# A change to a kernel

A Trainium2 kernel in raw Bass. Each change is traced through the code before it is run; then its result is given, and at the end why.

## The inputs

From the reference program:

~~~python
D_MODEL = 1024
BATCH = 1
SEQ = 1024
DEPTH = 1
N_MIXERS = 2
N_META = 16
CHUNK = 64
FRONT_PAD = CHUNK - N_META
MLSTM_HEADS = 4
MLSTM_DQK = 128
MLSTM_DV = 256
GLA_HEADS = 4
GLA_DK = 128
GLA_DV = 256
GLA_GATE_RANK = 16
GLA_TAU = 16.0
N_GROUPS = 4
EXPERTS_PER_GROUP = 8
N_EXPERTS = N_GROUPS * EXPERTS_PER_GROUP
TOP_K = 2
D_EXPERT = 512
MOE_BLOCK = 128
DEEPNORM_ALPHA = (2.0 * DEPTH) ** 0.25
DEEPNORM_BETA = (8.0 * DEPTH) ** -0.25
LN_EPS = 1e-5
NEG = -1e30
kernel_name = "hybrid_mlstm_gla_hier_moe_deepnorm"
~~~

The reference program's inputs, by name, type and shape:

~~~text
x: float32 [1, 1024, 1024]
meta_tokens: float32 [16, 1024]
l0_w_in: float32 [1024, 3080]
l0_b_gates: float32 [8]
l0_head_norm_w: float32 [1024]
l0_w_out: float32 [1024, 1024]
l0_ln1_g: float32 [1024]
l0_ln1_b: float32 [1024]
l0_w_group: float32 [1024, 4]
l0_b_group: float32 [4]
l0_w_router: float32 [1024, 32]
l0_b_router: float32 [32]
l0_w_gate: float32 [32, 1024, 512]
l0_w_up: float32 [32, 1024, 512]
l0_w_down: float32 [32, 512, 1024]
l0_ln2_g: float32 [1024]
l0_ln2_b: float32 [1024]
l1_w_in: float32 [1024, 3088]
l1_w_gate_up: float32 [16, 512]
l1_b_gate: float32 [512]
l1_head_norm_w: float32 [1024]
l1_w_out: float32 [1024, 1024]
l1_ln1_g: float32 [1024]
l1_ln1_b: float32 [1024]
l1_w_group: float32 [1024, 4]
l1_b_group: float32 [4]
l1_w_router: float32 [1024, 32]
l1_b_router: float32 [32]
l1_w_gate: float32 [32, 1024, 512]
l1_w_up: float32 [32, 1024, 512]
l1_w_down: float32 [32, 512, 1024]
l1_ln2_g: float32 [1024]
l1_ln2_b: float32 [1024]
~~~

## The kernel

This version passes the check below. Parts that the changes do not touch are left out, as marked.

~~~python
import concourse.bass as bass
from concourse import mybir
F32 = mybir.dt.float32
F32R = mybir.dt.float32r
BF16 = mybir.dt.bfloat16
I32 = mybir.dt.int32
U32 = mybir.dt.uint32
ALU = mybir.AluOpType
ACT = mybir.ActivationFunctionType
AX = mybir.AxisListType.X
P = 128
D = 1024
KC = D // P
NMETA = 16
T = 1024
NT = T // P
# ... lines 17 to 20 left out
DV = 256
QSCALE = DQ ** -0.5
ALPHA = 2.0 ** 0.25
EPS = 1e-5
NEG = -1e30
GROUPS = 4
PER_GROUP = 8
NE = 32
# ... lines 29 to 33 left out
ITEMS = NE + EXTRA
# ... lines 35 to 37 left out
K_TILES = ((0, 3), (3, 6), (6, 8))
# ... lines 39 to 53 left out
def build(nc, hcat, w_in, b_gates, head_norm_w, w_out, ln1_g, ln1_b, w_group, b_group, w_router,
# ... lines 55 to 60 left out
    ys = nc.dram_tensor("expert_rows", (2 * T, D), F32).ap()
# ... lines 62 to 64 left out
    offsets = {}
    def at(name, shape, dt=F32):
        n = 1
        for s in shape[1:]:
            n *= s
        t = nc.alloc_sbuf_tensor_at(name, list(shape), dt, offset=cursor[0])
        offsets[name] = cursor[0]
        cursor[0] += (n * (2 if dt == BF16 else 4) + 31) // 32 * 32
        assert cursor[0] <= nc.sbuf_usable_end, (name, cursor[0])
        return t
    ident = at("ident", [P, P])
    identb = at("identb", [P, P], BF16)
    maskb = at("maskb", [P, P], BF16)
# ... lines 78 to 84 stand in the diff
    hnw = at("hnw", [P, KC])
    wg_raw = at("wg_raw", [P, KC, 2 * H])
# ... lines 87 to 106 left out
    lst = at("lst", [P, 2, 6])
# ... lines 108 to 111 left out
    r_iota = at("r_iota", [P, P])
# ... lines 113 to 119 left out
    wts = at("wts", [P, NT, 2])
    fsum = at("fsum", [P, NT, 2])
    fneg = at("fneg", [P, NT])
    fsq = at("fsq", [P, NT])
    fvar = at("fvar", [P, NT])
    frs = at("frs", [P, NT])
    ftmp = at("ftmp", [P, NT])
# ... lines 127 to 157 left out
    vext = [at(f"vext{i}", [P, H, DV + 1]) for i in range(2)]
# ... lines 159 to 171 left out
    r_kn = at("r_kn", [P, 4, NT, 2])
    r_eq = at("r_eq", [P, NT, 2, EXTRA], BF16)
    def over(t, name, shape, dt=F32):
        return nc.alloc_sbuf_tensor_at(name, list(shape), dt, offset=offsets[t])
# ... lines 176 to 188 left out
    xg = [at(f"xg{i}", [P, D]) for i in range(2)]
# ... lines 190 to 195 left out
    yt = [at(f"yt{i}", [P, D]) for i in range(2)]
    tix = [at(f"tix{i}", [P, 1], I32) for i in range(2)]
    dix = [at(f"dix{i}", [P, 1], I32) for i in range(2)]
# ... lines 199 to 218 left out
    r_g4 = at("r_g4", [P, NT, GROUPS])
    r_s = at("r_s", [P, 4, NT])
    cursor[0] = offsets["qsT"]
# ... lines 222 to 225 left out
    assert cursor[0] <= offsets["r_kn"]
    cursor[0] = offsets["qsT"]
    r_ohrx = at("r_ohrx", [P, NT, 2, P], BF16)
    cursor[0] = offsets["qsT"]
    r_pr = at("r_pr", [P, NT, 2, NE], BF16)
    r_c8 = at("r_c8", [P, NT, 2, 8])
    assert cursor[0] <= offsets["r_kn"]
    hh = [over(("raw1", "whi0")[n // 4], f"hh{n}", [P, 4, D])[:, n % 4, :] for n in range(NT)]
# ... lines 234 to 242 stand in the diff
    N_BANK = (4, 5)
    U_BANK = (6, 7)
    Z_BANK = (0, 1, 4, 5)
    LIST_COLS = slice(0, NE)
    RANK_COLS = slice(64, 64 + NE)
    COUNT_COLS = slice(128, 128 + NE)
    CC_COLS = slice(384, 384 + NL)
    S = {}
# ... lines 251 to 259 left out
    e_lo = [sem(f"e_lo{k}") for k in range(3)]
# ... lines 261 to 267 left out
    tix_ready = [sem(f"tix_ready{s}") for s in range(2)]
    dix_ready = [sem(f"dix_ready{s}") for s in range(2)]
    scattered = [sem(f"scattered{s}") for s in range(2)]
    rows_landed = [sem(f"rows_landed{n}") for n in range(NT)]
    names = """wg_in small_in xm_landed ln1_in consts xT_mm x_hi x_lo wg_hi wg_lo wo_hi wo_lo grow_mm grow_cp
        gtok_mm g_cols g_logs b_mm aT_mm m_rows mb_mm g_arg gate_exp
        wi_arg wi_exp cm_split wi_split cm_in wi_in hi_done lo_done unit_mm unit_cp
        v_mm v_cp ones_ready kx_mm ks_done ksm_done e_mm ew_done s_mm sw_done b_row_mm qs_done n_mm num_done
        u_mm c_done rs_done nn_done gated_done ot_mm o_hi o_lo y_mm z_done h1_done h1_scale h1_mm ht_mm ht_cp lg_mm lg_done
# ... lines 277 to 283 stand in the diff
    down_w = w_down.rearrange("e (p k) n -> e p (k n)", k=FC)
# ... lines 285 to 300 left out
    def _(sp):
# ... lines 302 to 348 left out
        def load_expert(j, e, k, parts=range(2)):
            src = (gate_w, up_w, down_w)[k]
            for p in parts:
                wait(sp, e_lo[k], j * 2 + (p - 1))
                half = src[e, :, halves(p)] if isinstance(e, int) else src[bass.ds(e, 1), :, halves(p)].rearrange("e p n -> p (e n)")
# ... lines 354 to 362 left out
        sp.dma_start(wgr[:, :, 0:GROUPS], w_group.rearrange("(p k) n -> p k n", k=KC)).then_inc(N["ln1_in"], 16)
# ... lines 364 to 369 stand in the diff
            sp.wait_ge(stored[s], units_stored(s, UNITS - 1))
# ... lines 371 to 374 left out
        for c in range(2, NT):
            load_qk(c)
            load_o(c)
            if c == 5:
                sp.wait_ge(N["cc_out"], 16)
                sp.dma_start(cgb[:].rearrange("p a n -> p (a n)"), cc_dram.rearrange("(o a) n -> o (a n)", o=1).to_broadcast([P, 2 * NL])).then_inc(N["cc_in"], 16)
# ... lines 381 to 401 left out
        pairs_m1 = sp.value_load(npm1[0:1, 0:1], min_val=NE // 2 - 1, max_val=ITEMS // 2 - 1)
        def expert_of(j):
            return sp.value_load(eidx[0:1, bass.ds(j, 1)], min_val=0, max_val=NE - 1)
        with sp.Fori(3, pairs_m1) as i:
# ... lines 406 to 411 left out
        j = pairs_m1 * 2 + 1
# ... lines 413 to 415 left out
        sp.wait_ge(N["g_mm"], pairs_m1 * 4 + 4)
        sp.dma_start(g2, vec(ln2_g, P)).then_inc(N["ln2_in"], 16)
# ... lines 418 to 431 stand in the diff
            sp.wait_ge(N["f_out"], n + 1)
            sp.dma_start(out[n * P:(n + 1) * P, :], yy[n][:, 0, :]).then_inc(N["out_stored"], 16)
        for q in range(2):
            sp.wait_ge(N["f_out"], NT + q)
            c = slice(q * 512, (q + 1) * 512)
            sp.dma_start(out[T - P:T, c], yy[NT - 1][:, 0, c]).then_inc(N["out_stored"], 16)
        sp.wait_ge(N["out_stored"], 16 * (NT + 1))
    @block.gpsimd
    def _(pool):
        g = nc.gpsimd
        g.memset(ident[:], 0.0)
# ... lines 443 to 450 left out
        g.affine_select(out=ident[:], in_=ident[:], compare_op=ALU.not_equal, fill=1.0, base=0, pattern=[[-1, P]], channel_multiplier=1).then_inc(N["consts"], 1)
# ... lines 452 to 455 left out
        g.affine_select(out=selpos[:], in_=selpos[:], compare_op=ALU.not_equal, fill=1.0, base=0, pattern=[[-1, H], [0, P]], channel_multiplier=1)
# ... lines 457 to 463 stand in the diff
        g.iota(r_thr[:].bitcast(I32), [[P, 8]], base=P, channel_multiplier=0)
        pool.drain()
        g.tensor_copy(r_iota[:], r_iota[:].bitcast(I32))
        g.tensor_copy(r_val0[:], r_val0[:].bitcast(I32))
        g.tensor_copy(r_val1[:], r_val1[:].bitcast(I32))
        g.tensor_copy(r_thr[:], r_thr[:].bitcast(I32)).then_inc(N["consts"], 1)
        def store(u):
# ... lines 471 to 475 left out
            else:
                t0, t1 = ((0, 4), (4, 8))[a] if kind == "q" else K_TILES[a]
                dst = qk_rows[t0:t1, 0 if kind == "q" else 1, :, b, :].rearrange("n d t -> d n t")
                pool.dma_start(dst, stage[s][:, 0:(t1 - t0) * P].rearrange("d (n t) -> d n t", t=P)).then_inc(stored[s], 16)
# ... lines 480 to 483 left out
        pool.wait_ge(N["lo_done"], lo_count(4))
# ... lines 485 to 497 stand in the diff
                g.tensor_copy(rows, tokrow[:, bass.ds(j, 1)]).then_inc(tix_ready[b], 2)
                pool.wait_ge(N["xgT_mm"], (j - 1) * 2)
                pool.wait_ge(tix_ready[b], j - b + 2)
                pool.sem_inc(N["pool_passed"], 1)
            g.indirect_dma_start(xg[b][:], None, h1_dram[0:T, :], bass.IndirectOffsetOnAxis(rows.bitcast(U32), 0),
                                 bounds_check=last_token, oob_is_err=False).then_inc(gathered[b], 16)
        def scatter(j, b):
            jj = slice(j, j + 1) if isinstance(j, int) else bass.ds(j, 1)
            wait(pool, scattered[b], (j - b) * 8)
            g.tensor_copy(dix[b][:], dstrow[:, jj]).then_inc(dix_ready[b], 2)
            wait(pool, N["y_cp"], j * 2 + 2)
            wait(pool, dix_ready[b], j - b + 2)
            pool.sem_inc(N["pool_passed"], 1)
            g.indirect_dma_start(ys[0:2 * T, :], bass.IndirectOffsetOnAxis(dix[b][:].bitcast(U32), 0), yt[b][:], None,
# ... lines 512 to 523 stand in the diff
        pool.wait_ge(N["routed_n"], 1)
        pool.wait_ge(N["routed_x"], 1)
        pairs_m2 = pool.value_load(npm1[0:1, 2:3], min_val=NE // 2 - 2, max_val=ITEMS // 2 - 2)
        with pool.Fori(STATIC // 2, pairs_m2) as i:
            for b in range(2):
                scatter(i * 2 + b, b)
                gather(i * 2 + (4 + b), b)
        for j in range(4):
            scatter(pairs_m2 * 2 + j, j % 2)
    @block.scalar
    def _(act):
        a = nc.scalar
        def hi_count_part(g, part):
            act.wait_ge(raw_landed[g % 2], 16 * (g // 2 + g % 2))
            c = halves(part)
            a.activation(whi[g % 2][:, c], raw[g % 2][:, c], ACT.Copy).then_inc(N["hi_done"], 1)
# ... lines 540 to 542 left out
        def hi_first(part):
            act.wait_ge(first_landed[part], 16)
            c = slice(part * 1024, (part + 1) * 1024)
            a.activation(whi[0][:, c], raw[0][:, c], ACT.Copy).then_inc(N["hi_done"], 1)
        def wo_hi(q, ks_):
            act.wait_ge(out_landed[q], 16)
            act.wait_ge(N["v_mm"], len(VU) - 1 + q)
            for k in ks_:
                c = slice(k * 512, (k + 1) * 512)
                a.activation(whi[q][:, c], raw_out[q][:, c], ACT.Copy, scale=hnw[:, k:k + 1]).then_inc(N["wo_hi"], 1)
        def x_hi(n):
            for q in (2 * n, 2 * n + 1):
                half = q % 2
                act.wait_ge(N["xT_mm"], q + 1)
                a.activation(xhi[:, 4 * half:4 * half + 4, tile_cols(n)], ps[4 + q % 4][:].rearrange("p (k t) -> p k t", k=4), ACT.Copy).then_inc(N["x_hi"], 1)
        def x_hi_meta():
            act.wait_ge(N["xT_mm"], 2 * NT + 1)
            a.activation(xhl[:, :, 0:NMETA], ps[4][:, 0:KC * NMETA].rearrange("p (k t) -> p k t", k=KC), ACT.Copy)
            a.activation(xhi[:, :, 0:NMETA], ps[4][:, 0:KC * NMETA].rearrange("p (k t) -> p k t", k=KC), ACT.Copy).then_inc(N["x_hi"], 1)
        def evac(u):
# ... lines 563 to 568 left out
            elif kind == "q":
                a.activation(stage[s][:], ps[s][:], ACT.Copy, scale=QSCALE).then_inc(N["unit_cp"], 1)
            else:
# ... lines 572 to 575 left out
                a.activation(stage[s][:, 0:w - m0], ps[s][:, m0:w], ACT.Copy).then_inc(N["unit_cp"], 1)
# ... lines 577 to 581 left out
        a.activation(wg16[:, :, 0:2 * H], wg_raw[:], ACT.Copy).then_inc(N["wg_hi"], 1)
# ... lines 583 to 590 left out
        for u in range(NT, UNITS):
# ... lines 592 to 594 left out
            if u == Q0 - 1:
                act.wait_ge(N["g_cols"], 1)
                a.activation(gtmp[:], glf[:], ACT.Exp, scale=-1.0).then_inc(N["g_logs"], 1)
# ... lines 598 to 603 left out
            if u == K0 + 2:
                act.wait_ge(N["wi_arg"], 1)
                a.activation(wi[:], wi[:], ACT.Exp).then_inc(N["wi_exp"], 1)
            if u == K0 + 4:
                act.wait_ge(N["g_arg"], 1)
                a.activation(gexp[:], garg[:], ACT.Exp)
                a.activation(wprev[:], warg[:], ACT.Exp).then_inc(N["gate_exp"], 1)
        hi(5)
        def v_evac(i):
            m, q = VU[i]
            act.wait_ge(N["v_mm"], i + 1)
            if m == NT:
                act.wait_ge(N["cm_in"], 48)
                act.wait_ge(N["wi_in"], 48)
                a.activation(vext[1][0:2 * NMETA, 2 * q:2 * q + 2, 0:DV], ps[V_BANK[q]][0:2 * NMETA, :].rearrange("p (h d) -> p h d", h=2), ACT.Copy).then_inc(N["v_cp"], 1)
            else:
                wait(act, N["u_mm"], 4 * m if m else 0)
                a.activation(vext[m % 2][:, 2 * q:2 * q + 2, 0:DV], ps[V_BANK[q]][:].rearrange("p (h d) -> p h d", h=2), ACT.Copy).then_inc(N["v_cp"], 1)
# ... lines 622 to 632 left out
        def gated_hi(c):
            for q in range(2):
                act.wait_ge(N["ot_mm"], 2 * c + q + 1)
                a.activation(xhi[:, 4 * q:4 * q + 4, tile_cols(c)], ps[U_BANK[q]][:].rearrange("p (k t) -> p k t", k=4), ACT.Copy).then_inc(N["o_hi"], 1)
        def copies(c):
            wait(act, N["gated_done"], c)
            for h in range(H):
                act.wait_ge(N["n_mm"], 4 * c + h + 1)
                a.activation(num[:, h, :], ps[N_BANK[h % 2]][:, 0:DV + 1], ACT.Copy).then_inc(N["num_done"], 1)
        def logit_constants():
            act.wait_ge(N["cc_mm"], 1)
            a.activation(ccs[:], ps[N_BANK[0]][0:2, CC_COLS], ACT.Copy).then_inc(N["cc_cp"], 1)
# ... lines 645 to 677 left out
        def z_T(i):
            for q in range(2):
# ... lines 680 to 683 left out
                a.activation(h1T[:, 4 * q:4 * q + 4, :], ps[U_BANK[q]][:].rearrange("p (k t) -> p k t", k=4), ACT.Copy).then_inc(N["ht_cp"], 1)
        def hi_expert(j, k, p):
            wait(act, ex_landed[k][p], j * 16 + 16)
            if k == 0:
                wait(act, N["g_mm"], j * 2 + (p - 1))
# ... lines 689 to 692 left out
            a.activation(whi[k][:, halves(p)], raw_e[k][:, halves(p)], ACT.Copy).then_inc(e_hi[k], 1)
        def xg_hi(j, b):
            for q in range(2):
                wait(act, N["xgT_mm"], j * 2 + (q + 1))
                if q == 0:
                    wait(act, N["u2_mm"], j * 2 - 2)
                a.activation(xghi[b][:, 4 * q:4 * q + 4, :].rearrange("p k t -> p (k t)"), ps[q][:], ACT.Copy).then_inc(N["xg_hi"], 1)
        def silu(j):
            wait(act, N["g_mm"], j * 2 + 2)
            wait(act, N["gu_done"], j)
            a.activation(sg[:], ps[2][:], ACT.Silu).then_inc(N["silu_done"], 1)
        def hidden_hi(j):
            wait(act, N["guT_mm"], j + 1)
            wait(act, N["y2_mm"], j * 3)
            a.activation(ghi[:].rearrange("p k t -> p (k t)"), ps[4][:], ACT.Copy).then_inc(N["g_hi"], 1)
        def y_out(j, b, q):
            if q == 0:
                wait(act, scattered[b], (j - b) * 8)
            wait(act, N["y2_mm"], j * 3 + (1 + 2 * q))
            a.activation(yt[b][:, q * 512:(q + 1) * 512], ps[5 + q][:], ACT.Copy).then_inc(N["y_cp"], 1)
# ... lines 713 to 719 left out
        for q in range(2):
            act.wait_ge(N["h1_mm"], q + 1)
            a.activation(z1[1][:, q * 512:(q + 1) * 512], ps[Z_BANK[2 + q]][:], ACT.Copy).then_inc(N["h1_done"], 1)
        act.wait_ge(N["h1_done"], NT + 1)
        act.dma_start(h1_dram[T - P:T, :], z1[1][:]).then_inc(h1_stored[1], 16)
# ... lines 725 to 730 stand in the diff
        hi_expert(1, 0, 0)
        xg_hi(1, 1)
        hi_expert(1, 0, 1)
# ... lines 734 to 752 stand in the diff
                silu(j + 1)
            if ahead == 2:
                hi_expert(j + 2, 0, 1)
# ... lines 756 to 762 stand in the diff
            if ahead:
# ... lines 764 to 767 left out
        pairs_m1 = act.value_load(npm1[0:1, 0:1], min_val=NE // 2 - 1, max_val=ITEMS // 2 - 1)
        with act.Fori(3, pairs_m1) as i:
            item(i * 2, 0)
# ... lines 771 to 796 stand in the diff
        tt, ts, stt = v.tensor_tensor, v.tensor_scalar, v.scalar_tensor_tensor
        def rsqrt(y, x, tmp):
            ts(x, x, EPS, None, ALU.add)
            dve.drain()
            newton_rsqrt(y, x, tmp)
        def newton_rsqrt(y, x, tmp):
            ts(y.bitcast(I32), x.bitcast(I32), -0.5, float(0x5F3759DF), ALU.mult, ALU.add)
            dve.drain()
            for _ in range(3):
                tt(tmp, y, y, ALU.mult)
                dve.drain()
                stt(tmp, tmp, -0.5, x, ALU.mult, ALU.mult)
                dve.drain()
                stt(y, tmp, 1.5, y, ALU.add, ALU.mult)
                dve.drain()
# ... lines 812 to 831 left out
        def wo_lo(q, ks_):
            for k in ks_:
                dve.wait_ge(N["wo_hi"], KC * q + k + 1)
                c = slice(k * 512, (k + 1) * 512)
                stt(wlo[q][:, c], raw_out[q][:, c], hnw[:, k:k + 1], whi[q][:, c].bitcast(F32), ALU.mult, ALU.subtract).then_inc(N["wo_lo"], 1)
        def x_lo(n):
            for q in (2 * n, 2 * n + 1):
                half = q % 2
                dve.wait_ge(N["x_hi"], q + 1)
                cols = (slice(None), slice(4 * half, 4 * half + 4), tile_cols(n))
                tt(xlo[cols], ps[4 + q % 4][:].rearrange("p (k t) -> p k t", k=4), xhi[cols].bitcast(F32), ALU.subtract).then_inc(N["x_lo"], 1)
# ... lines 843 to 870 left out
        stt(glf[:], gts[:, :, H:2 * H], -1.0, gts[:, :, H:2 * H], ALU.mult, ALU.max).then_inc(N["g_cols"], 1)
        lo(2)
        dve.wait_ge(N["g_logs"], 1)
        ts(gtmp[:], gtmp[:], 1.0, None, ALU.add).then_inc(N["g_cols"], 1)
        dve.wait_ge(N["g_logs"], 2)
        stt(glf[:], gts[:, :, H:2 * H], 0.0, gtmp[:], ALU.min, ALU.subtract).then_inc(N["g_cols"], 1)
# ... lines 877 to 898 left out
        tt(wi[:].rearrange("p (n t) -> p n t", t=P), mcar[:, 1:NG].unsqueeze(2).to_broadcast([H, NT, P]), cm[:, 1:, :], ALU.subtract).then_inc(N["wi_arg"], 1)
# ... lines 900 to 930 left out
        tt(ks[0:2 * NMETA], ps[F_BANK[0]][0:2 * NMETA, :].rearrange("p (h d) -> p h d", h=H), gtmp[0:2 * NMETA, 0, :].unsqueeze(2).to_broadcast([2 * NMETA, H, DQ]), ALU.mult).then_inc(N["ksm_done"], 1)
        dve.wait_ge(N["cm_in"], 48)
        for h in range(H):
            dve.wait_ge(N["u_mm"], h + 1)
            v.tensor_copy(cst[:, h, 0:DV], ps[U_BANK[h % 2]][:, 0:DV])
            ts(cst[:, h, DV:DV + 1], ps[U_BANK[h % 2]][:, DV:DV + 1], 0.5, None, ALU.mult).then_inc(N["c_done"], 1)
# ... lines 937 to 940 left out
        def scale_k(c):
            dve.wait_ge(N["kx_mm"], c + 2)
            dve.wait_ge(N["u_mm"], 4 * c + 4)
            tt(ks[:], ps[F_BANK[0]][:].rearrange("p (h d) -> p h d", h=H), gexp[:, 1, 1 + c, :].unsqueeze(2).to_broadcast([P, H, DQ]), ALU.mult).then_inc(N["ks_done"], 1)
# ... lines 945 to 948 left out
        def head_norm(c):
# ... lines 950 to 963 left out
            mean = bmv[:, :, 0:1].rearrange("p h o -> p (h o)")
# ... lines 965 to 975 left out
        def gated_lo(c):
            for q in range(2):
                dve.wait_ge(N["o_hi"], 2 * c + q + 1)
                cols = (slice(None), slice(4 * q, 4 * q + 4), tile_cols(c))
# ... lines 980 to 986 left out
        def residual(i, q):
# ... lines 988 to 993 left out
            stt(z1[i % 2][:, s], hres[i % 2][:, s], ALPHA, ps[Z_BANK[(2 * i + q) % 4]][:], ALU.mult, ALU.add).then_inc(N["z_done"], 1)
# ... lines 995 to 1016 left out
        def shift(i):
            b = i % 2
            stt(h1t[b][:], h1t[b][:], lmv[:, b, 2:3], b1[:], ALU.mult, ALU.add).then_inc(N["h1_done"], 1)
# ... lines 1020 to 1025 left out
        def logit_terms():
            dve.wait_ge(N["cc_in"], 16)
            dve.wait_ge(N["ln1_in"], 16 * 8)
            dve.wait_ge(N["ones_ready"], 1)
            dve.wait_ge(N["n_mm"], 4 * NT)
            dve.wait_ge(N["consts"], 3)
# ... lines 1032 to 1036 left out
        def choice(i):
            b, row = i % 2, lg[:, i, :]
            dve.wait_ge(N["lg_mm"], i + 1)
            stt(row, cgb[:, 0, :], lmv[:, b, 0:1], ps[F_BANK[0]][:, 0:NL], ALU.mult, ALU.add).then_inc(N["lg_done"], 1)
# ... lines 1041 to 1058 left out
            tt(r_a[:, i, :], r_oh[:, i, 0, :], r_oh[:, i, 1, :], ALU.add).then_inc(N["r_hot"], 1)
# ... lines 1060 to 1071 left out
        def slots(i):
# ... lines 1073 to 1077 left out
            tt(r_ohr[i % 2][:], iota_s, r_rank[:, i, :].unsqueeze(2).to_broadcast([P, 2, P]), ALU.is_equal).then_inc(N["r_slot"], 1)
# ... lines 1079 to 1103 left out
        def item_list():
# ... lines 1105 to 1112 left out
            ts(npm1[:, 2:3], npm1[:, 0:1], -1.0, None, ALU.add).then_inc(N["routed_n"], 1)
# ... lines 1114 to 1123 left out
        def past_128_items():
# ... lines 1125 to 1127 left out
            tt(base, base, over_c, ALU.add)
            dve.drain()
            stt(item_x, over_c, 1.0, base, ALU.min, ALU.mult)
            dve.drain()
            tt(r_eq[:].rearrange("p n k j -> p (n k) j"), r_iota[:, 1:EXTRA + 1].unsqueeze(1).to_broadcast([P, 2 * NT, EXTRA]),
               item_x.unsqueeze(2).to_broadcast([P, 2 * NT, EXTRA]), ALU.is_equal)
        def past_128_values():
            dve.drain()
            tt(r_rhsx[0], r_eq[:], r_val0[:].unsqueeze(1).unsqueeze(3).to_broadcast([P, NT, 2, EXTRA]), ALU.mult)
            tt(r_rhsx[1], r_eq[:], r_val1[:].unsqueeze(2).unsqueeze(3).to_broadcast([P, NT, 2, EXTRA]), ALU.mult)
        def past_128_slots(half):
            slot = pairs(r_kn[:, 2])
            m = slice(half * NT, half * NT + NT)
            tt(r_ohrx[:].rearrange("p n k s -> p (n k) s")[:, m, :], r_iota[:].unsqueeze(1).to_broadcast([P, NT, P]), slot[:, m].unsqueeze(2).to_broadcast([P, NT, P]), ALU.is_equal).then_inc(N["rx_done"], 1)
        def rows_past_128():
            dve.wait_ge(N["rx_mm"], 1)
# ... lines 1144 to 1152 stand in the diff
            dve.drain()
            tt(r_s[:, 2, :], r_s[:, 2, :], r_s[:, 3, :], ALU.mult)
            dve.drain()
# ... lines 1156 to 1169 stand in the diff
            weigh(c)
            if c < NT - 1:
# ... lines 1172 to 1228 left out
        ts(inverse_diag[:], ident[:], lmv[:, 1, 2:3], None, ALU.mult).then_inc(N["h1_scale"], 1)
        choice(NT - 1)
        marks(NT - 1)
        def lo_expert(j, k, p):
            wait(dve, e_hi[k], j * 2 + (p + 1))
            tt(wlo[k][:, halves(p)], raw_e[k][:, halves(p)], whi[k][:, halves(p)].bitcast(F32), ALU.subtract).then_inc(e_lo[k], 1)
        slots(NT - 1)
        so_far(NT - 1)
        dve.drain()
# ... lines 1238 to 1243 stand in the diff
                s = slice(4 * q, 4 * q + 4)
                tt(xglo[b][:, s, :].rearrange("p k t -> p (k t)"), ps[q][:], xghi[b][:, s, :].rearrange("p k t -> p (k t)").bitcast(F32), ALU.subtract).then_inc(N["xg_lo"], 1)
# ... lines 1246 to 1250 left out
            wait(dve, N["g_hi"], j + 1)
            tt(glo[:].rearrange("p k t -> p (k t)"), ps[4][:], ghi[:].rearrange("p k t -> p (k t)").bitcast(F32), ALU.subtract).then_inc(N["g_lo"], 1)
# ... lines 1253 to 1258 stand in the diff
            lo_expert(0, 2, p)
        lo_expert(1, 0, 0)
        xg_lo(1, 1)
        lo_expert(1, 0, 1)
        def item(j, b, ahead=2):
            times_up(j)
            if ahead:
# ... lines 1266 to 1273 stand in the diff
                lo_expert(j + 1, 1, 1)
            if ahead == 2:
# ... lines 1276 to 1303 left out
        pairs_m1 = dve.value_load(npm1[0:1, 0:1], min_val=NE // 2 - 1, max_val=ITEMS // 2 - 1)
        with dve.Fori(6, pairs_m1) as i:
            item(i * 2, 0)
            item(i * 2 + 1, 1)
# ... lines 1308 to 1361 stand in the diff
    def _(pe):
# ... lines 1363 to 1369 left out
        def x_T(n):
            pe.wait_ge(xt_landed[n % 2], 16 * (n // 2 + 1))
            xv = xt[n % 2][:].rearrange("p (m k) -> p k m", k=KC)
            for half in range(2):
                q = 2 * n + half
                wait(pe, N["x_lo"], q - 3)
                for k in range(4):
                    last = t.transpose(ps[4 + q % 4][:, k * P:(k + 1) * P], xv[:, 4 * half + k, :], ident[:])
# ... lines 1378 to 1439 left out
        def logit_constants():
            pe.wait_ge(N["ln1_in"], 16 * 8)
            pe.wait_ge(N["ones_ready"], 1)
# ... lines 1443 to 1449 left out
        pe.wait_ge(N["consts"], 1)
# ... lines 1451 to 1465 left out
        pe.wait_ge(N["consts"], 2)
# ... lines 1467 to 1701 left out
        pe.wait_ge(N["counted"], 1)
        t.matmul(ps[U_BANK[1]][:, COUNT_COLS], onesb[:], r_acum[:, NT, :], start=True, stop=True).then_inc(N["cnt_mm"], 1)
        def rows_T(j, b):
# ... lines 1705 to 1707 left out
            for q in range(2):
                for k in range(4):
                    last = t.transpose(ps[q][:, k * P:(k + 1) * P], xv[:, 4 * q + k, :], ident[:])
                last.then_inc(N["xgT_mm"], 1)
        def up_or_gate(j, b, k, bank, done, chunks=range(KC)):
            wh = whi[k][:].rearrange("p (k n) -> p k n", k=KC)
            wl = wlo[k][:].rearrange("p (k n) -> p k n", k=KC)
            for kk in chunks:
                if kk % 4 == 0:
                    wait(pe, e_lo[k], j * 2 + (kk // 4 + 1))
                last = mm3(ps[bank][:], xghi[b][:, kk, :], xglo[b][:, kk, :], wh[:, kk, :], wl[:, kk, :], kk == 0, kk == KC - 1)
                if kk % 4 == 3:
                    last.then_inc(done, 1)
# ... lines 1721 to 1740 left out
        def down(j):
            wait(pe, N["g_lo"], j + 1)
            wait(pe, N["y_cp"], j * 2)
            wh = whi[2][:].rearrange("p (k n) -> p k n", k=FC)
            wl = wlo[2][:].rearrange("p (k n) -> p k n", k=FC)
            for q in range(2):
                c = slice(q * 512, (q + 1) * 512)
                for k in range(FC):
                    if q == 0 and k % 2 == 0:
                        wait(pe, e_lo[2], j * 2 + (k // 2 + 1))
# ... lines 1751 to 1770 left out
        pe.wait_ge(e_lo[0], 1)
        awake(U_BANK[0], 8)
        pe.wait_ge(e_lo[0], 2)
# ... lines 1774 to 1781 left out
        pairs_m1 = pe.value_load(npm1[0:1, 0:1], min_val=NE // 2 - 1, max_val=ITEMS // 2 - 1)
        with pe.Fori(6, pairs_m1) as i:
            item(i * 2, 0)
            item(i * 2 + 1, 1)
        item(pairs_m1 * 2, 0, ahead=1)
# ... lines 1787 to 1815 stand in the diff
        "b_router", "w_gate", "w_up", "w_down", "ln2_g", "ln2_b"]
def kernel(x, meta_tokens, **params):
# ... lines 1818 to 1822 left out
    rows = np.concatenate([np.asarray(meta_tokens), x[0]])
    arrays = {"hcat": rows}
    args = [nc.dram_tensor("hcat", rows.shape, F32, kind="ExternalInput").ap()]
# ... lines 1826 to 1828 left out
    out = nc.dram_tensor("out", (T, D), F32, kind="ExternalOutput").ap()
# ... lines 1830 to 1832 left out
~~~

## The check

Each version is built for the chip and then run in the instruction-level simulator with its race detector on. The run must end, and the outputs must be finite and agree with the reference within bounds. A version can fail by a data race, a semaphore race, a deadlock, NaN or inf, wrong values, a read of memory that it has not written, or a refusal by the build. The simulator fills memory that was never written with NaN and refuses most reads of bytes that still belong to an earlier tile.

## Change 1, to the kernel above

~~~diff
--- before.py
+++ after.py
@@ -78,7 +78,7 @@
     upto = at("upto", [P, P])
     beforeb = at("beforeb", [P, P], BF16)
     onesb = at("onesb", [P, P], BF16)
-    ones = at("ones", [P, 2])
+    ones = at("ones", [P, 4])
     sel = at("sel", [3 * H, H, P], BF16)
     cm_rows = at("cm_rows", [3 * H, NT, P], BF16)
     wi_rows = at("wi_rows", [3 * H, NT, P], BF16)
@@ -234,9 +234,18 @@
     yy = [over(("raw_up", "raw_down", "whi1", "wlo1")[n // 2], f"yy{n}", [P, 2, 2, D])[:, n % 2] for n in range(NT)]
     ln2_gb = over("wlo0", "ln2_gb", [P, 2, D])
     g2, b2 = ln2_gb[:, 0, :], ln2_gb[:, 1, :]
-    diags = nc.alloc_sbuf_tensor_at("diags", [P, 11, P], F32, offset=offsets["wlo0"] + 2 * D * 4)
-    BY_PE = (1, 3, 4, 6, 7)
-    SUM_BANK = {1: (0, 1), 3: (2, 3), 4: (4, 7), 6: (5, 6), 7: (0, 1)}
+    fstd = over("lst", "fstd", [P, NT])
+    BY_PE = (4, 5, 6, 7)
+    diags = nc.alloc_sbuf_tensor_at("diags", [P, 1 + 2 * len(BY_PE), P], F32, offset=offsets["wlo0"] + 2 * D * 4)
+    SUM_BANK = {4: (0, 1), 5: (2, 3), 6: (4, 7), 7: (5, 6)}
+    LAST_BANK = {0: (0, 1), 1: (2, 3), 2: (4, 7), 3: (5, 6)}
+    EARLY = 4
+    FSCALED = (1, 2, 3, 7)
+    ALPHA_READY, WEIGHT_READY = 4, {4: 6, 5: 9, 6: 11, 7: 13}
+    last_hot = over("xg0", "last_hot", [P, EARLY, P])
+    last_cols = over("xg1", "last_cols", [P, 8])
+    last_w = nc.alloc_sbuf_tensor_at("last_w", [P, 3, EARLY], F32, offset=offsets["xg1"] + 64)
+    clear = over("r_kn", "clear", [P, 256])
     ps = [nc.alloc_psum_tensor(f"bank{i}", [P, 512], F32) for i in range(8)]
     V_BANK = (0, 1)
     F_BANK = (2, 3)
@@ -277,7 +286,7 @@
         cc_mm cc_cp cc_out cc_in wg_scaled r_hot rk_mm r_slot list_mm counted cnt_mm routed routed_n
         rx_done rx_mm routed_x w_arg w_exp pool_passed
         xgT_mm xg_hi xg_lo g_mm silu_done u2_mm gu_done guT_mm g_hi g_lo y2_mm y_cp
-        ln2_in f_scaled diag_in second_landed f_mm f_sum f_mean f_sq f_out out_stored""".split()
+        ln2_in f_scaled diag_in second_landed f_mm f_cp f_mean f_sq f_out out_stored""".split()
     N = {n: sem(n) for n in names}
     gate_w = w_gate.rearrange("e (p k) n -> e p (k n)", k=KC)
     up_w = w_up.rearrange("e (p k) n -> e p (k n)", k=KC)
@@ -364,6 +373,9 @@
         sp.dma_start(wgr[:, :, GPAD:], w_router.rearrange("(p k) n -> p k n", k=KC)).then_inc(N["ln1_in"], 16)
         sp.dma_start(bgr[:, 0:GROUPS], vec(b_group, P)).then_inc(N["ln1_in"], 16)
         sp.dma_start(bgr[:, GPAD:], vec(b_router, P)).then_inc(N["ln1_in"], 16)
+        sp.wait_ge(N["ones_ready"], 1)
+        for n in range(EARLY):
+            sp.dma_start(ys[2 * n * P:2 * (n + 1) * P, :].rearrange("(p a) (r c) -> p (a r) c", a=2, c=256), clear[:].unsqueeze(1).to_broadcast([P, 8, 256])).then_inc(rows_landed[n], 16)
         sp.wait_ge(N["lo_done"], lo_count(5))
         sp.dma_start(raw_out[0][:].rearrange("p (k n) -> p k n", k=KC), w_out[:, 0:512].rearrange("(p k) n -> p k n", k=KC)).then_inc(out_landed[0], 16)
         for s in range(3):
@@ -418,14 +430,19 @@
         sp.dma_start(b2, vec(ln2_b, P)).then_inc(N["ln2_in"], 16)
         for n in range(NT):
             t0 = n * P
+            if n < EARLY:
+                sp.wait_ge(rows_landed[n], 16)
             sp.dma_start(hh[n], h1_dram[t0:t0 + P, :]).then_inc(rows_landed[n], 16)
-        for s in range(2):
-            sp.wait_ge(scattered[s], pairs_m1 * 16 + 16)
-        for n in range(NT):
+        sp.wait_ge(scattered[0], pairs_m1 * 16 + 16)
+        sp.wait_ge(scattered[1], pairs_m1 * 16)
+        for n in range(EARLY):
+            sp.wait_ge(e_lo[1 + n // 2], pairs_m1 * 4 + 4)
+            sp.wait_ge(rows_landed[n], 32)
+            t0 = n * P
+            sp.dma_start(yy[n].rearrange("p a d -> p (a d)"), ys[2 * t0:2 * (t0 + P), :].rearrange("(p a) d -> p (a d)", a=2)).then_inc(rows_landed[n], 16)
+        sp.wait_ge(scattered[1], pairs_m1 * 16 + 16)
+        for n in range(EARLY, NT):
             sp.wait_ge(rows_landed[n], 16)
-        for k in range(2):
-            sp.dma_start(yy[0][:, k, :], ys[0:2 * P, :].rearrange("(p a) d -> a p d", a=2)[k]).then_inc((rows_landed[0], N["second_landed"])[k], 16)
-        for n in range(1, NT):
             t0 = n * P
             sp.dma_start(yy[n].rearrange("p a d -> p (a d)"), ys[2 * t0:2 * (t0 + P), :].rearrange("(p a) d -> p (a d)", a=2)).then_inc(rows_landed[n], 16)
         for n in range(NT - 1):
@@ -457,7 +474,8 @@
         for i in range(3):
             g.affine_select(out=sel[:], in_=sel[:], compare_op=ALU.not_equal, fill=1.0, base=-H * i, pattern=[[-1, H], [0, P]], channel_multiplier=1)
             pool.drain()
-        g.memset(ones[:], 1.0).then_inc(N["consts"], 1)
+        g.memset(ones[:, 2:4], EPS)
+        g.memset(ones[:, 0:2], 1.0).then_inc(N["consts"], 1)
         g.iota(r_iota[:].bitcast(I32), [[1, P]], base=0, channel_multiplier=0)
         g.iota(r_val0[:].bitcast(I32), [[1, 2]], base=1, channel_multiplier=2)
         g.iota(r_val1[:].bitcast(I32), [[2 * P, NT]], base=0, channel_multiplier=0)
@@ -485,13 +503,16 @@
         g.memset(wgr[:, :, GROUPS:GPAD], 0.0)
         g.memset(bgr[:, GROUPS:GPAD], NEG)
         for b in range(2):
-            last = g.memset(vext[b][:, :, DV:DV + 1], 1.0)
-        last.then_inc(N["ones_ready"], 1)
+            g.memset(vext[b][:, :, DV:DV + 1], 1.0)
+        g.memset(clear[:], 0.0).then_inc(N["ones_ready"], 1)
         last_token, last_row = pool.to_reg(T - 1), pool.to_reg(2 * T - 1)
         def gather(j, b):
             if isinstance(j, int):
                 rows = tokrow[:, j:j + 1]
                 wait(pool, N["xgT_mm"], (j - 1) * 2 if j > 1 else 0)
+                if j in (4, 5):
+                    g.memset(xg[b][:], 0.0).then_inc(tix_ready[b], 2)
+                    pool.wait_ge(tix_ready[b], STATIC + 4)
             else:
                 rows = tix[b][:]
                 pool.wait_ge(gathered[b], (j - b) * 8)
@@ -512,12 +533,14 @@
                                  bounds_check=last_row, oob_is_err=False).then_inc(scattered[b], 16)
         STATIC = 12
         for s in range(2):
-            pool.sem_inc(tix_ready[s], STATIC + 4)
+            pool.sem_inc(tix_ready[s], STATIC + 2)
         for s in range(2):
             pool.wait_ge(h1_stored[s], 16 * (NT // 2))
         pool.wait_ge(N["routed"], 1)
         for j in range(4):
             gather(j, j % 2)
+        for n in range(EARLY):
+            pool.wait_ge(rows_landed[n], 16)
         for j in range(STATIC):
             scatter(j, j % 2)
             gather(4 + j, j % 2)
@@ -725,6 +748,9 @@
         for p in range(2):
             hi_expert(0, 1, p)
         hi_expert(0, 2, 0)
+        act.wait_ge(N["w_arg"], 1)
+        a.activation(r_g4[:], r_g4[:], ACT.Exp)
+        a.activation(r_s[:, 1, :], r_s[:, 0, :], ACT.Exp).then_inc(N["w_exp"], 1)
         xg_hi(0, 0)
         a.activation(ftmp[:, 0:1], ones[:, 0:1], ACT.Silu)
         hi_expert(0, 2, 1)
@@ -734,19 +760,23 @@
         silu(0)
         def scale_rows(tiles):
             for n in tiles:
-                act.wait_ge(rows_landed[n], 16)
+                act.wait_ge(rows_landed[n], 32)
                 a.activation(hh[n], hh[n], ACT.Copy, scale=ALPHA).then_inc(N["f_scaled"], 1)
+        def weight_diagonals(tiles):
+            for n in tiles:
+                for k in range(2):
+                    a.activation(diags[:, 1 + 2 * BY_PE.index(n) + k, :], ident[:], ACT.Copy, scale=wts[:, n, k:k + 1]).then_inc(N["f_scaled"], 1)
         def item(j, b, ahead=2):
             if ahead:
                 hi_expert(j + 1, 1, 0)
                 hi_expert(j + 1, 1, 1)
             if not ahead:
-                scale_rows((0, 2))
+                scale_rows((0,))
             hidden_hi(j)
             if not ahead:
-                act.wait_ge(N["w_arg"], 1)
-                a.activation(r_g4[:], r_g4[:], ACT.Exp)
-                a.activation(r_s[:, 1, :], r_s[:, 0, :], ACT.Exp).then_inc(N["w_exp"], 1)
+                scale_rows((1, 2))
+                a.activation(diags[:, 0, :], ident[:], ACT.Copy, scale=ALPHA).then_inc(N["f_scaled"], 1)
+                weight_diagonals((4,))
             if ahead == 2:
                 hi_expert(j + 2, 0, 0)
             if ahead:
@@ -756,7 +786,7 @@
                 xg_hi(j + 2, b)
             y_out(j, b, 0)
             if not ahead:
-                scale_rows((5,))
+                scale_rows((3,))
             if ahead:
                 hi_expert(j + 1, 2, 0)
             y_out(j, b, 1)
@@ -771,26 +801,33 @@
             item(i * 2 + 1, 1)
         item(pairs_m1 * 2, 0, ahead=1)
         item(pairs_m1 * 2 + 1, 1, ahead=0)
-        def squares(n, done):
-            act.wait_ge(N["f_mean"], done)
+        def squares(n):
+            act.wait_ge(N["f_mean"], n + 1)
             a.activation(yy[n][:, 0, :], hh[n], ACT.Square, bias=fneg[:, n:n + 1], accum_out=fsq[:, n:n + 1]).then_inc(N["f_sq"], 1)
         def sums_out(n):
             for q in range(2):
-                act.wait_ge(N["f_mm"], 2 * BY_PE.index(n) + q + 1)
-                a.activation(hh[n][:, q * 512:(q + 1) * 512], ps[SUM_BANK[n][q]][:], ACT.Copy, accum_out=fsum[:, n, q:q + 1]).then_inc(N["f_sum"], 1)
-        squares(0, 1)
-        sums_out(1)
-        squares(2, 2)
-        squares(1, 3)
-        sums_out(3)
-        squares(3, 4)
-        squares(5, 5)
+                act.wait_ge(N["f_mm"], 1 + 2 * EARLY + 2 * BY_PE.index(n) + q + 1)
+                a.activation(hh[n][:, q * 512:(q + 1) * 512], ps[SUM_BANK[n][q]][:], ACT.Copy, accum_out=fsum[:, n, q:q + 1]).then_inc(N["f_cp"], 1)
+        def deviations(cols):
+            act.drain()
+            a.activation(fstd[:, cols], fsq[:, cols], ACT.Sqrt, bias=ones[:, 2:3], scale=1.0 / D).then_inc(N["f_sq"], 1)
+        weight_diagonals((5, 6, 7))
+        squares(0)
+        a.activation(fstd[:, 0:1], ones[:, 0:1], ACT.Sqrt)
+        squares(1)
+        squares(2)
         sums_out(4)
-        squares(4, 6)
+        squares(3)
+        deviations(slice(0, 4))
+        squares(4)
+        sums_out(5)
+        squares(5)
+        deviations(slice(4, 6))
         sums_out(6)
-        squares(6, 7)
+        squares(6)
         sums_out(7)
-        squares(7, 8)
+        squares(7)
+        deviations(slice(6, 8))
     @block.vector
     def _(dve):
         v = nc.vector
@@ -1144,9 +1181,10 @@
             v.memset(r_big[:], 1e6)
             dve.drain()
             token_rows(U_BANK[1], slice(0, EXTRA), NE).then_inc(N["routed_x"], 1)
-        def expert_weights():
+        def weight_arguments():
             tt(r_g4[:], lg[:, :, 0:GROUPS], r_gv[:, :, 0:1].to_broadcast([P, NT, GROUPS]), ALU.subtract)
             tt(r_s[:, 0, :], r_tv[:, :, 1], r_tv[:, :, 0], ALU.subtract).then_inc(N["w_arg"], 1)
+        def expert_weights():
             dve.wait_ge(N["w_exp"], 1)
             red(r_s[:, 2, :], r_g4[:], ALU.add)
             ts(r_s[:, 3, :], r_s[:, 1, :], 1.0, None, ALU.add)
@@ -1156,14 +1194,26 @@
             v.reciprocal(wts[:, :, 0], r_s[:, 2, :])
             dve.drain()
             tt(wts[:, :, 1], wts[:, :, 0], r_s[:, 1, :], ALU.mult)
-        def weight_diagonals(j):
-            dve.drain()
-            dve.wait_ge(N["g_mm"], j * 2 + 2)
-            ts(diags[:, 0, :], ident[:], ALPHA, None, ALU.mult)
-            for i, n in enumerate(BY_PE):
-                for k in range(2):
-                    last = ts(diags[:, 1 + 2 * i + k, :], ident[:], wts[:, n, k:k + 1], None, ALU.mult)
+        def last_tokens(j):
+            dve.wait_ge(tix_ready[1], j + 1)
+            dve.wait_ge(dix_ready[1], j + 1)
+            dve.wait_ge(N["xgT_mm"], j * 2 + 2)
+            v.tensor_copy(last_cols[:, 0:1], tix[1][:])
+            v.tensor_copy(last_cols[:, 1:2], dix[1][:])
+            dve.drain()
+            stt(last_cols[:, 3:4], last_cols[:, 0:1], -2.0, last_cols[:, 1:2], ALU.mult, ALU.add)
+            dve.drain()
+            ts(last_cols[:, 2:3], last_cols[:, 3:4], -1.0, 1.0, ALU.mult, ALU.add)
+            for n in range(EARLY):
+                last = ts(last_hot[:, n, :], r_iota[:], float(n * P), last_cols[:, 0:1], ALU.add, ALU.is_equal)
             last.then_inc(N["diag_in"], 1)
+        def last_weights():
+            dve.wait_ge(N["f_mm"], 1)
+            for k in range(2):
+                tt(last_w[:, k, :], ps[5][:, 0:2 * EARLY].rearrange("p (n k) -> p k n", k=2)[:, k, :], wts[:, 0:EARLY, k], ALU.mult)
+            dve.drain()
+            tt(last_w[:, 2, :], last_w[:, 0, :], last_w[:, 1, :], ALU.add).then_inc(N["diag_in"], 1)
+            dve.drain()
         for c in range(NT):
             if c:
                 head_norm(c - 1)
@@ -1238,6 +1288,7 @@
         dve.sem_inc(N["counted"], 1)
         dve.wait_ge(N["list_mm"], NT)
         token_rows(F_BANK[1], LIST_COLS, 0).then_inc(N["routed"], 1)
+        weight_arguments()
         def xg_lo(j, b):
             for q in range(2):
                 wait(dve, N["xg_hi"], j * 2 + (q + 1))
@@ -1253,6 +1304,7 @@
         for p in range(2):
             lo_expert(0, 0, p)
         lo_expert(0, 1, 0)
+        expert_weights()
         xg_lo(0, 0)
         lo_expert(0, 1, 1)
         for p in range(2):
@@ -1266,8 +1318,7 @@
                 lo_expert(j + 1, 1, 0)
             hidden_lo(j)
             if not ahead:
-                expert_weights()
-                weight_diagonals(j)
+                last_tokens(j)
             if isinstance(j, int) and j == 11:
                 rows_past_128()
             if ahead:
@@ -1308,54 +1359,72 @@
         item(pairs_m1 * 2, 0, ahead=1)
         item(pairs_m1 * 2 + 1, 1, ahead=0)
         def expert_sum(n):
-            dve.wait_ge(N["f_scaled"], (0, 2, 5).index(n) + 1)
-            dve.wait_ge(rows_landed[n], 32)
+            dve.wait_ge(N["f_scaled"], FSCALED[n])
+            dve.wait_ge(rows_landed[n], 48)
             stt(hh[n], yy[n][:, 0, :], wts[:, n, 0:1], hh[n], ALU.mult, ALU.add)
             dve.drain()
-            if n == 0:
-                dve.wait_ge(N["second_landed"], 16)
-            stt(hh[n], yy[n][:, 1, :], wts[:, n, 1:2], hh[n], ALU.mult, ALU.add, accum_out=fsum[:, n, 0:1])
-            dve.drain()
-            ts(fneg[:, n:n + 1], fsum[:, n, 0:1], -1.0 / D, None, ALU.mult).then_inc(N["f_mean"], 1)
+            stt(hh[n], yy[n][:, 1, :], wts[:, n, 1:2], hh[n], ALU.mult, ALU.add)
+        def mean(n):
+            ts(fneg[:, n:n + 1], fsum[:, n, 0:1], fsum[:, n, 1:2], -1.0 / D, ALU.add, ALU.mult).then_inc(N["f_mean"], 1)
+        def last_rows(n):
+            for q in range(2):
+                c = slice(q * 512, (q + 1) * 512)
+                dve.wait_ge(N["f_mm"], 1 + 2 * n + q + 1)
+                stt(hh[n][:, c], ps[LAST_BANK[n][q]][:], last_w[:, 2, n:n + 1], hh[n][:, c], ALU.mult, ALU.add, accum_out=fsum[:, n, q:q + 1])
+            dve.drain()
+            mean(n)
         def mean_by_pe(n):
-            dve.wait_ge(N["f_sum"], 2 * BY_PE.index(n) + 2)
-            ts(fneg[:, n:n + 1], fsum[:, n, 0:1], fsum[:, n, 1:2], -1.0 / D, ALU.add, ALU.mult).then_inc(N["f_mean"], 1)
+            dve.wait_ge(N["f_cp"], 2 * BY_PE.index(n) + 2)
+            mean(n)
         def centred(n):
             dve.drain()
             stt(yy[n][:, 1, :], hh[n], fneg[:, n:n + 1], g2, ALU.add, ALU.mult)
-        def spread(m):
-            cols = slice(m, m + 4)
-            dve.wait_ge(N["f_sq"], m + 4)
+        def spread(cols, counted):
+            dve.wait_ge(N["f_sq"], counted - 1)
             ts(fvar[:, cols], fsq[:, cols], 1.0 / D, EPS, ALU.mult, ALU.add)
-            dve.drain()
-            newton_rsqrt(frs[:, cols], fvar[:, cols], ftmp[:, cols])
+            dve.wait_ge(N["f_sq"], counted)
+            v.reciprocal(frs[:, cols], fstd[:, cols])
+            dve.drain()
+            tt(ftmp[:, cols], frs[:, cols], frs[:, cols], ALU.mult)
+            dve.drain()
+            stt(ftmp[:, cols], ftmp[:, cols], -0.5, fvar[:, cols], ALU.mult, ALU.mult)
+            dve.drain()
+            stt(frs[:, cols], ftmp[:, cols], 1.5, frs[:, cols], ALU.add, ALU.mult)
+            dve.drain()
         def final(n, c=slice(0, D)):
             stt(yy[n][:, 0, c], yy[n][:, 1, c], frs[:, n:n + 1], b2[:, c], ALU.mult, ALU.add).then_inc(N["f_out"], 1)
+        expert_sum(0)
+        expert_sum(1)
+        last_weights()
+        expert_sum(2)
+        last_rows(0)
         dve.wait_ge(N["ln2_in"], 32)
-        expert_sum(0)
         centred(0)
-        expert_sum(2)
-        mean_by_pe(1)
+        expert_sum(3)
+        last_rows(1)
+        centred(1)
+        last_rows(2)
         centred(2)
-        centred(1)
-        mean_by_pe(3)
+        last_rows(3)
         centred(3)
-        expert_sum(5)
-        spread(0)
+        mean_by_pe(4)
+        centred(4)
+        spread(slice(0, 4), 5)
         final(0)
         final(1)
-        mean_by_pe(4)
-        centred(4)
+        mean_by_pe(5)
         centred(5)
         final(2)
         final(3)
+        spread(slice(4, 6), 8)
+        final(4)
         mean_by_pe(6)
         centred(6)
+        final(5)
         mean_by_pe(7)
         centred(7)
-        spread(4)
-        for n in range(4, NT - 1):
-            final(n)
+        spread(slice(6, 8), 11)
+        final(6)
         for q in range(2):
             final(NT - 1, slice(q * 512, (q + 1) * 512))
     @block.tensor
@@ -1787,29 +1856,34 @@
         item(pairs_m1 * 2 + 1, 1, ahead=0)
         def residual_in(n):
             pe.wait_ge(rows_landed[n], 16)
+            pe.wait_ge(N["f_mean"], n - EARLY + 1)
             for q in range(2):
                 t.matmul(ps[SUM_BANK[n][q]][:], diags[:, 0, :], hh[n][:, q * 512:(q + 1) * 512], start=True, stop=False)
         def experts_in(n):
+            pe.wait_ge(N["f_scaled"], WEIGHT_READY[n])
             pe.wait_ge(rows_landed[n], 32)
             for q in range(2):
                 for k in range(2):
                     last = t.matmul(ps[SUM_BANK[n][q]][:], diags[:, 1 + 2 * BY_PE.index(n) + k, :], yy[n][:, k, q * 512:(q + 1) * 512], start=False, stop=k == 1)
                 last.then_inc(N["f_mm"], 1)
+        def last_in(n):
+            for q in range(2):
+                t.matmul(ps[LAST_BANK[n][q]][:], last_hot[:, n, :], yt[1][:, q * 512:(q + 1) * 512], start=True, stop=True).then_inc(N["f_mm"], 1)
         pe.wait_ge(N["diag_in"], 1)
-        residual_in(1)
-        residual_in(3)
-        pe.wait_ge(scattered[1], pairs_m1 * 16 + 16)
-        residual_in(4)
+        pe.wait_ge(N["y_cp"], pairs_m1 * 4 + 3)
+        for n in range(EARLY):
+            last = t.matmul(ps[5][:, 2 * n:2 * n + 2], last_hot[:, n, :], last_cols[:, 2:4], start=True, stop=True)
+        last.then_inc(N["f_mm"], 1)
         pe.wait_ge(N["y_cp"], pairs_m1 * 4 + 4)
-        pe.wait_ge(rows_landed[0], 32)
-        residual_in(6)
-        experts_in(1)
-        experts_in(3)
-        pe.wait_ge(N["f_sum"], 2)
-        residual_in(7)
-        experts_in(4)
-        experts_in(6)
-        experts_in(7)
+        last_in(0)
+        last_in(1)
+        last_in(2)
+        pe.wait_ge(N["diag_in"], 2)
+        last_in(3)
+        pe.wait_ge(N["f_scaled"], ALPHA_READY)
+        for n in range(EARLY, NT):
+            residual_in(n)
+            experts_in(n)
     block.__exit__(None, None, None)
     dma_ok.__exit__(None, None, None)
 _INS = ["w_in", "b_gates", "head_norm_w", "w_out", "ln1_g", "ln1_b", "w_group", "b_group", "w_router",
~~~

### Trace

1. Hunks in order.
- `ones` widens to [P,4].
- `fstd` lies over `lst`, `last_hot` over `xg0`, `last_cols` and `last_w` over `xg1`, `clear` over `r_kn`. `diags` has 9 slabs. Bank tables and counts are new.
- `f_sum` becomes `f_cp`.
- SP zero-fills `ys` rows 0..1023, adding 16 to `rows_landed[0..3]`.
- SP loads `yy[0..3]` before the last scatter and `yy[4..7]` after it.
- Pool writes EPS into `ones[:, 2:4]`, clears `clear`, clears `xg` at gathers 4 and 5, and waits for the zero-fill.
- ACT moves the weight exponentials earlier, builds the diagonals and takes square roots.
- DVE moves the weights earlier and adds `last_tokens`, `last_weights`, `last_rows` and a new `spread`.
- PE adds one-hot matmuls and reorders the sums.

2. Counts on `tix_ready` and `dix_ready`. `tix_ready` starts at 14, and the memset at gather 4 or 5 adds 2, so `STATIC + 4` = 16 is met. Dynamic gathers start at j = 16: 16+2 = 18 = j-b+2 for b=0, and for j=17, b=1 also 18. The last item j is odd and at least 31, so both semaphores finish at j+1, which is what `last_tokens` awaits.

3. Are `xg0` and `xg1` free for `last_hot` and `last_cols`? `xgT_mm` at `j * 2 + 2` covers the transposes of every item. The last gather is `pairs_m2*2+3 = pairs_m1*2+1`, the last item itself, so no later gather writes there. `last_cols` takes 32 bytes and `last_w` 48 bytes from offset 64, without overlap.

4. `f_scaled`: tiles 0, 1, 2 give 1..3, the ALPHA slab 4, tile 4's slabs 5 and 6, tile 3 gives 7, then 9, 11 and 13. `FSCALED`, `ALPHA_READY` and `WEIGHT_READY` agree. `f_sq`: four squares then a root make 5, two then a root 8, two then a root 11, matching `spread`. `f_mm`: 1 for the counts, 2..9 for `last_in`, 10..17 for the sums, matching `1 + 2 * EARLY + ...`.

5. PSUM. The count matmul enters bank 5 after `y_cp` reaches `pairs_m1*4+3`, which is the read of bank 5 by `y_out(j, b, 0)`. `last_in(3)` reuses 5 and 6 after `diag_in` 2, when `last_weights` has read bank 5, and after the final `y_cp`. `residual_in(4)` reuses 0 and 1 after `f_mean` 1, which follows `last_rows(0)`; tiles 5, 6, 7 wait for 2, 3, 4. Each pair matches `LAST_BANK`, so these reuses are ordered.

6. Could the tail hang? ACT runs `sums_out(4)` before `squares(3)`. `sums_out(4)` needs only `yy[4]`, the diagonals and `f_mean` 1. DVE reaches `last_rows(3)` with no wait on the squares, and `mean_by_pe(4)` comes after that. For the early exponentials, `weight_arguments()` precedes `expert_weights()` on DVE, and ACT reaches `w_exp` after item 0's `hi_expert` calls. No cycle appears.

7. Are the overlays of `yy[0..3]` free? They lie over `raw_up` and `raw_down`; `e_lo[1 + n // 2]` at `pairs_m1 * 4 + 4` is the final low split of those buffers. The diagonals start 8192 bytes into `wlo0`, beyond `ln2_gb`, and ACT writes them after `hidden_hi(j)`, whose `guT_mm` follows the last gate product. `wts` precedes that through `gu_done`.

8. `clear` is 1024 bytes over `r_kn`, whose own size is 4*8*2*4 = 256, so it reaches into `r_eq` and perhaps beyond. The first writers of `r_kn` are in left-out lines; Pool's wait on `rows_landed` before scatter 0 can order later items by way of `scattered`. This cannot be decided here and carries no weight.

9. DRAM `ys`. Which scatters precede the early loads? SP has `sp.wait_ge(scattered[0], pairs_m1 * 16 + 16)` and `sp.wait_ge(scattered[1], pairs_m1 * 16)`. With pairs_m1 = 15, item 30 is the last on slot 0 and item 31 the last on slot 1. `scattered[1]` receives 16 for each odd item, 1..31, 256 in all; SP waits for 240, so item 31 is excluded on purpose. SP then reads `ys[2 * t0:2 * (t0 + P), :]` for n = 0..3, rows 0..1023.

10. What holds item 31's scatter until those reads have landed? `scatter(31, 1)` waits for `scattered[1]` >= 240, `y_cp` >= 64 and `dix_ready[1]` >= 32. The first is the same event SP awaits. The second comes from ACT's `y_out(j, b, 1)`, issued after `scale_rows((3,))`, which waits for `rows_landed[3]` >= 32. Those 32 are the zero-fill and the `hh` load; the `yy` load takes the count to 48. `dix_ready` follows Pool's own copy. None awaits 48.

11. Is there an indirect order? DVE awaits 48 only in `expert_sum`, after its item work, and nothing there feeds `y_cp`. PE awaits `rows_landed` only for tiles 4..7, after its last down product. SP's second `scattered[1]` wait orders only the loads of tiles 4..7. So the indirect write to `ys[0:2 * T, :]` and the four reads can be in flight together. The Trainium skill states that DMAs are not ordered by shared engines or queues; only a wait on the completion semaphore orders them.

12. Do they touch the same bytes? The destination is `2*token + choice`, shown by `dix - 2*tix` being used as the choice. `last_hot` exists to add item 31's rows for tokens below 512, so the design expects such rows, inside 0..1023. In the passing code both `scattered` totals preceded every `ys` load. Consecutive scatters overlap in flight there too, but they write distinct rows; here a read covers the whole range.

13. Consequence in values: if the read sees zeros, `last_rows` adds the missing rows once. If the scatter lands first, `yy` already holds them and `last_rows` adds them a second time. The SP reads may usually start first, since item 31's down products remain, but that is timing only.

14. Weighing: counts, banks and overlays close where visible, and `clear` over `r_kn` stays undecided. The unordered read of `ys` rows 0..1023 against the last scatter is the fault met first, with double counting as its possible result. The forecast is a data race in DRAM; the remaining doubt is whether item 31 holds tokens below 512 in the checked input.

Verdict before the run: it fails with a data race (chance of passing: 33 in 100).

### Result

The version failed with a data race.

~~~text
RaceCondition: Single-core race (core 0)
READ(expert_rows) without proper synchronization with prior op WRITE(expert_rows) that updates scattered1 to 256, but this READ only waited on scattered1 >= 240. Both are SDMA packets (numbered per (queue, engine) ring, over the whole run, in the order their producers registered them): prior is packet #99 on SWDGE queue 0 (qPoolDynamic) engine 0; current is packets on HWDGE queue of SP (qSPDynamicHW) engines 0,1,2,3,4,5,6,7,8,9,10,11,12,13,14,15 (#276 on engine 0): different DMA queues, and nothing but a waited semaphore orders packets across queues. Remedy: wait the earlier DMA's semaphore be [cut]
Prior Instruction I-1111 :  PL DMACopy out=[dt.float32@expert_rows_set:[[1024, 2048], [1, 1024]]] in=[dt.float32@yt1_170_set:[[1024, 128], [1, 1024]], dt.uint32@dix1_174_set:[[1, 128], [1, 1]], R[Pool_val_2047_839]] queue=qPoolDynamic mode=Copy oob_is_err=False cce_op=AluOpType.bypass single_packet=False ant_dge_precooked=False  update:S[scattered1]+=16
Current Instruction I-671 :  SP DMACopy wait:S[rows_landed0]>=32 out=[dt.float32@yy0_212_set:[[4096, 128], [1, 2048]]] in=[dt.float32@expert_rows_set:[[2048, 128], [1, 2048]]] queue=qSPDynamicHW mode=Copy oob_is_err=True cce_op=AluOpType.bypass single_packet=False ant_dge_precooked=True  update:S[rows_landed0]+=16
~~~

## Trying a fix

Step 10 found this: I-1111 is the last item's scatter, raising `scattered1` to 256, and I-671 the `yy0` load that waited only for 240; the message's Remedy is cut. Pool must hold that scatter until all four early loads bring `rows_landed` to 48; raising SP's wait would undo the early reads.

~~~diff
--- before.py
+++ after.py
@@ -523,5 +523,5 @@
             g.indirect_dma_start(xg[b][:], None, h1_dram[0:T, :], bass.IndirectOffsetOnAxis(rows.bitcast(U32), 0),
                                  bounds_check=last_token, oob_is_err=False).then_inc(gathered[b], 16)
-        def scatter(j, b):
+        def scatter(j, b, final=False):
             jj = slice(j, j + 1) if isinstance(j, int) else bass.ds(j, 1)
             wait(pool, scattered[b], (j - b) * 8)
@@ -530,4 +530,7 @@
             wait(pool, dix_ready[b], j - b + 2)
             pool.sem_inc(N["pool_passed"], 1)
+            if final:
+                for n in range(EARLY):
+                    pool.wait_ge(rows_landed[n], 48)
             g.indirect_dma_start(ys[0:2 * T, :], bass.IndirectOffsetOnAxis(dix[b][:].bitcast(U32), 0), yt[b][:], None,
                                  bounds_check=last_row, oob_is_err=False).then_inc(scattered[b], 16)
@@ -553,5 +556,5 @@
                 gather(i * 2 + (4 + b), b)
         for j in range(4):
-            scatter(pairs_m2 * 2 + j, j % 2)
+            scatter(pairs_m2 * 2 + j, j % 2, j == 3)
     @block.scalar
     def _(act):
~~~

A count of 48 means that zero-fill, `hh` load and `yy` load have landed, so the last scatter follows every early read and its rows are added once. The loads need `scattered[0]`, 240 on `scattered[1]`, `e_lo` and 32, none of which the held scatter supplies, so no cycle appears. The `dix` copy stays ahead of the wait. The remaining risk is a tail fault that the first race hid, such as a value error or an overlay. Chance of passing: 77 in 100.

The patched version passed the check.

The run confirms that holding the last scatter on Pool until `rows_landed[0..3]` reach 48 removes the reported race, with no cycle and no further fault in the check; the patched version was not run on a chip. It is a cure: the early loads now always land before the last scatter is issued, and `last_rows` still supplies its rows. Given up is the overlap between that scatter and these loads. No other printed place needs the wait.

## Why change 1 failed

The rule comes from the Trainium skill's page on DMA: only a waited completion semaphore orders DMAs on different queues. Before the change, SP waited for both `scattered` totals before any load from `ys`, so every load followed every scatter.

A chip would be exposed as well: if item 31 holds a token below 512 and its row lands first, that row is counted twice. Such a run was not run.

The trace in hindsight. Steps 9 to 12 decided it: the wait for 240, the missing wait for 48, and the overlap with rows 0..1023.

Step 1's "before the last scatter" holds only of SP's waits: in change 1 nothing ordered that scatter after the loads.

Step 6 is false twice. "needs only `yy[4]`, the diagonals and `f_mean` 1": PE issues the sums of tile 4 after `last_in(3)`, hence after `diag_in` 2, and needs `hh[4]` too; no cycle follows. "after item 0's `hi_expert` calls": `hi_expert(0, 2, 1)` comes later.

Step 12's "a read covers the whole range" is too wide: I-671 reads 256 rows, and the four early loads together read rows 0..1023, half of `ys`; the overlap stands. Step 8 rested on left-out lines; the patched version keeps `clear` over `r_kn`, and its run shows no fault there. Step 7's `gu_done` link also rests on left-out lines.

To carry over. When a DMA that reads a tensor is moved ahead of a DMA on another queue that writes it, check that their bytes cannot overlap, or that one is issued only once its engine is ordered after the other's completion, for example by a wait, direct or through other waits, on the other's completion semaphore. Adding the missing rows later does not order the two DMAs.
